# A change to a kernel

A Trainium2 kernel in raw Bass for eight cores. Each change is traced through the code before it is run; then its result is given, and at the end why.

## The inputs

From the reference program:

~~~python
D_MODEL = 1024
BATCH = 1
SEQ = 16384
DEPTH = 1
W_A = 3 * D_MODEL // 2
CONV_K = 3
CHUNK = 128
DH_B = 128
H_B = D_MODEL // DH_B
W_B = H_B * DH_B
D_FF = 4 * D_MODEL
N_PROJ = 3 * W_A + 2 * W_B + 2 * D_MODEL
LN_EPS = 1e-5
ALPHA = (2.0 * DEPTH) ** 0.25
BETA = (8.0 * DEPTH) ** -0.25
OFF_BA = 0
OFF_CA = OFF_BA + W_A
OFF_HA = OFF_CA + W_A
OFF_UB = OFF_HA + W_A
OFF_VB = OFF_UB + W_B
OFF_GA = OFF_VB + W_B
OFF_GB = OFF_GA + D_MODEL
kernel_name = "hybrid_shortconv_gmlp_deepnorm_encoder"
def setup_inputs(seed: int = 0) -> dict:
    key = jax.random.key(seed)
    ks = jax.random.split(key, 20)
    L = DEPTH
    def nrm(k, shape, scale):
        return jax.random.normal(k, shape, jnp.float32) * scale
    return {
        "x": nrm(ks[0], (BATCH, SEQ, D_MODEL), 1.0),
        "w_in": nrm(ks[1], (L, D_MODEL, N_PROJ), D_MODEL ** -0.5),
        "b_gate": nrm(ks[2], (L, 2 * D_MODEL), 0.02),
        "conv_w": nrm(ks[3], (L, CONV_K, W_A), CONV_K ** -0.5),
        "v_norm_g": 1.0 + nrm(ks[4], (L, W_B), 0.02),
        "v_norm_b": nrm(ks[5], (L, W_B), 0.02),
        "w_s": nrm(ks[6], (L, H_B, CHUNK, CHUNK), CHUNK ** -0.5),
        "b_s": 1.0 + nrm(ks[7], (L, H_B, CHUNK), 0.02),
        "w_pa": nrm(ks[8], (L, W_A, D_MODEL), W_A ** -0.5),
        "w_pb": nrm(ks[9], (L, W_B, D_MODEL), W_B ** -0.5),
        "w_o": nrm(ks[10], (L, D_MODEL, D_MODEL), BETA * D_MODEL ** -0.5),
        "ln1_g": 1.0 + nrm(ks[11], (L, D_MODEL), 0.02),
        "ln1_b": nrm(ks[12], (L, D_MODEL), 0.02),
        "w_ff1": nrm(ks[13], (L, D_MODEL, D_FF), BETA * D_MODEL ** -0.5),
        "w_ff2": nrm(ks[14], (L, D_FF, D_MODEL), BETA * D_FF ** -0.5),
        "ln2_g": 1.0 + nrm(ks[15], (L, D_MODEL), 0.02),
        "ln2_b": nrm(ks[16], (L, D_MODEL), 0.02),
    }
~~~

## The kernel

This version passes the check below. Parts that the changes do not touch are left out, as marked.

~~~python
import numpy as np
import concourse.bass as bass
import concourse.mybir as mybir
from concourse.bass_utils import run_bass_kernel_spmd
from contextlib import ExitStack
F32 = mybir.dt.float32
BF16 = mybir.dt.bfloat16
AF = mybir.ActivationFunctionType
ALU = mybir.AluOpType
NCORES = 8
D = 1024
SEQ = 16384
TOK = SEQ // NCORES
T = 1024
ST = TOK // T
# ... lines 16 to 29 left out
F2_ORDER = ("M4", "M3", "M2", "M6", "M1", "M5", "M7")
F2_PLAIN = {"M2": 0, "M5": 1}
F2_PLACE = {"M3": 0, "M4": 1, "M1": 2, "M6": 3, "M7": 4}
F2_BY_CHUNK = ("M4", "M3", "M2", "M6")
def weight_blocks():
    blocks = []
    def add(name, k0, nk, cols):
        blocks.append((name, k0, nk, cols))
# ... lines 38 to 53 left out
    for g in range(4):
        c = ((g * 256, 256),)
        p["YZ"].append((
# ... lines 57 to 63 left out
    p["F2"] = [[add("w2q" if m in F2_PLAIN else "scratch", q * 4, 4, ((0, 512),)) for q in range(4)] for m in F2_ORDER]
# ... lines 65 to 74 left out
def y_no(st, oc, name, half):
    at = ("ya", "ga", "yb", "gb").index(name)
    return st * 64 + oc * 8 + (half * 4 + at if oc == 7 else at * 2 + half)
def gate_no(st, oc, name, half):
    at = ("ga", "gb").index(name)
    return st * 32 + oc * 4 + (half * 2 + at if oc == 7 else at * 2 + half)
# ... lines 81 to 83 left out
def beats(kinds):
    return [(b, kind, b - late) for b in range(N_PAIR + 1) for kind, late in kinds if 0 <= b - late < N_PAIR]
# ... lines 86 to 90 left out
def w_no(st, kind, n):
    return st * N_W + W_SEQ.index((kind, n))
def added_no(st, kind, n):
    return st * N_3 + ADDED.index((kind, n))
def squared_no(st, kind, n):
    return st * N_3 + SQUARED.index((kind, n))
# ... lines 97 to 117 left out
    for ca in range(0 if st else 4, 12):
        for i in range(3):
            yield "third", ca, i
            if i:
                yield from side_steps(st, ca, i - 1)
        yield "conv", ca, 0
        yield from side_steps(st, ca, 2)
        for half in range(2):
            yield "b", ca, half
        yield from side_steps(st, ca, 3)
Y_ORDER = [(name, half) for name in ("ya", "ga", "yb", "gb") for half in range(2)]
Y_ORDER_END = [(name, half) for half in range(2) for name in ("ya", "ga", "yb", "gb")]
def y_steps():
    for oc in range(8):
        for name, half in (Y_ORDER_END if oc == 7 else Y_ORDER):
            yield oc, name, half
O_EARLY = ((), (("mid", 0),), (("xbf", 0), ("mid", 1)), (("xbf", 1), ("mid", 2)), (("xbf", 2), ("mid", 3)),
           (("xbf", 3),), (("mid", 4),), (("xbf", 4), ("mid", 5)))
O_LATE = {0: (("xbf", 5), ("mid", 6)), 3: (("xbf", 6), ("mid", 7)), 6: (("xbf", 7),)}
def f1_steps():
    for half in range(2):
        for fc in range(N_CONV):
            yield fc, half
F2_BANK = {"M4": 4, "M3": 0, "M2": 4, "M6": 0, "M1": 4, "M5": 0, "M7": 4}
F2_AFTER = {"M2": "M4", "M6": "M3", "M1": "M2", "M5": "M6", "M7": "M1"}
F2_SUMS = ("M2", "M6", "M1", "M5", "M7")
F2_INTO = {
    "M4": ((1, 0, 1, "first"), (0, 0, 1, "first")),
    "M3": ((0, 1, 1, "first"),),
    "M2": ((1, 0, 1, "last"), (1, 1, -1, "first")),
    "M6": ((1, 1, 1, ""),),
    "M1": ((1, 1, 1, "last"),),
    "M5": ((0, 1, 1, "last"), (0, 0, -1, "")),
    "M7": ((0, 0, 1, "last"),),
# ... lines 152 to 178 stand in the diff
O_FIRST = (2, 3, 0, 1, 4, 5, 6, 7)
O_SECOND = (2, 3, 4, 5, 6, 7, 0, 1)
O_BANKS = (3, 4, 5, 0, 3, 4, 6, 7)
O_HALO_BANKS = (2, 2, 1, 2)
SCALE_AT = {0: 1, 1: 2, 3: 3, 2: 4}
def block_uses():
    uses = {}
    for g, (lo, hi, b) in enumerate(W_PLAN["A"]):
        uses[lo] = uses[hi] = ("ch", g, 0)
        uses[b] = ("b", g, 0)
    for g, u in enumerate(W_PLAN["U"]):
        uses[u] = ("u", g, 0)
    for g, ids in enumerate(W_PLAN["YZ"]):
        for i, name in zip(ids, ("ya", "ya", "ga", "yb", "gb")):
            uses[i] = (name, g, 0)
    for g, i in enumerate(W_PLAN["F1"]):
        uses[i] = ("f1", g, 0)
    for n, ids in enumerate(W_PLAN["F2"]):
        for q, i in enumerate(ids):
            uses[i] = ("f2", n, q)
    return uses
USES = block_uses()
def build_program():
    nc = bass.Bass("TRN2", target_bir_lowering=False)
    x_d = nc.dram_tensor("x", [TOK, D], F32, kind="ExternalInput").ap()
    xh_d = nc.dram_tensor("xhT", [128, ST * 16], F32, kind="ExternalInput").ap()
    xT_d = nc.dram_tensor("xT", [ST * 1024, T], F32, kind="ExternalInput").ap()
    w0_d = nc.dram_tensor("wfirst", [2 * 1024, 512], F32, kind="ExternalInput").ap()
    wb_d = nc.dram_tensor("wblk", [NWB * 128, 2048], F32, kind="ExternalInput").ap()
    w2_d = nc.dram_tensor("w2q", [16 * 128, 2048], F32, kind="ExternalInput").ap()
    sc_d = nc.dram_tensor("scratch", [5 * 4 * 128, 2048], BF16, kind="Internal").ap()
    wg_d = nc.dram_tensor("wbig", [2 * 128, 8192], F32, kind="ExternalInput").ap()
    cv_d = nc.dram_tensor("colvecs", [128, NCV], F32, kind="ExternalInput").ap()
    wsT_d = nc.dram_tensor("wsT", [128, 1024], F32, kind="ExternalInput").ap()
# ... lines 213 to 218 left out
    with ExitStack() as es:
# ... lines 220 to 237 left out
        xhf = sb("xhf", [128, ST * 16], F32)
# ... lines 239 to 306 left out
        def landed(i):
            return 16 * sum(1 for j in range(i % NS, i + 1, NS) if j not in OPENED and BY_SP[j % NBLK] == BY_SP[i % NBLK])
        def block(st, b):
            i = st * NBLK + b
            nk, ncol = W_BLOCKS[b][2], sum(n for _, n in W_BLOCKS[b][3])
            return ring[:, i % NS, 0:nk * ncol].rearrange("p (k n) -> p k n", k=nk)
        def freed(i):
# ... lines 314 to 325 left out
            if what == "f2":
                return (pe_f2, m_no(st, F2_ORDER[g], 3) + 1) if q == 3 else (pe_fq, (st * 7 + g) * 3 + q + 1)
            return pe_y, y_no(st, 2 * g + 1, what, 1) + 1
        with nc.Block() as block_:
            @block_.tensor
            def _(e):
                def group(bank, pairs, done=None, n=512, o=0):
                    for k, (l, r) in enumerate(pairs):
# ... lines 334 to 340 left out
                def opening():
# ... lines 342 to 393 left out
                    for gi in (2, 3, 0, 1):
                        e.wait_ge(d_col, O_FIRST.index(gi) + 1)
# ... lines 396 to 399 left out
                    for gi in O_SECOND:
                        if gi >= 4:
                            e.wait_ge(d_col, O_FIRST.index(gi) + 1)
                        if gi == 7:
                            e.wait_ge(a_xh, 1)
                            e.wait_ge(d_col, 8 + O_SECOND.index(2) + 1)
# ... lines 406 to 416 left out
                    for k in range(8):
# ... lines 418 to 421 left out
                        if k < 4:
                            e.wait_ge(d_col, 8 + O_SECOND.index(bank) + 1)
                        elif k < 6:
                            e.wait_ge(d_a, O_BANKS.index(bank) + 1)
                        else:
                            e.wait_ge(d_col, 8 + O_SECOND.index(bank) + 1)
                        if k == 0:
                            e.wait_ge(a_hy, 1)
                        if k == 1:
                            e.wait_ge(d_col, 8 + O_SECOND.index(1) + 1)
# ... lines 432 to 442 left out
                def stage_a(st):
                    for kind, a, b in a_steps(st):
                        if kind == "third":
# ... lines 446 to 458 left out
                            for p in range(2):
                                if t in (0, 1):
                                    e.wait_ge(*((d_a, 4), (a_hy, 3), (a_hy, 4), (d_a, 5))[2 * t + p])
                                elif t in (24, 25):
                                    e.wait_ge(d_f2, into_done(0, "M5", bank + p))
# ... lines 464 to 471 left out
                        elif kind == "b":
# ... lines 473 to 477 left out
                            if st and ca == 0:
                                e.wait_ge(d_f2, into_done(0, "M7", 2 + half))
# ... lines 480 to 482 left out
                        elif kind == "v":
# ... lines 484 to 489 left out
                            elif tt == 0:
                                e.wait_ge(l_wide, 32 * st + 16)
                                if st:
                                    e.wait_ge(d_f2, into_done(0, "M7", 1))
# ... lines 494 to 534 left out
                def stage_y(st):
                    for oc, name, half in y_steps():
                        ids = W_PLAN["YZ"][oc // 2]
                        js = slice((oc % 2) * 128, (oc % 2 + 1) * 128)
                        hs = slice(half * 512, (half + 1) * 512)
                        bank = 2 * ("ya", "ga", "yb", "gb").index(name) + half
                        fresh = oc % 2 == 0 and half == 0
                        if name == "ya":
                            if oc == 0:
                                e.wait_ge(d_a, ab_no(st, 11, half) + 1)
                                e.wait_ge((d_m, a_gu)[half], st * 16 + 15)
                            else:
                                e.wait_ge(d_gate, gate_no(st, oc - 1, "ga", half) + 1)
# ... lines 548 to 552 left out
                        elif name == "yb":
                            if oc == 0:
                                e.wait_ge(d_bb, st * 16 + 15 + half)
                                e.wait_ge(*((d_m, st * 16 + 16), (a_gu, st * 16 + 16))[half])
                            else:
                                e.wait_ge(d_gate, gate_no(st, oc - 1, "gb", half) + 1)
# ... lines 559 to 562 left out
                        else:
                            if oc == 0 and name == "ga":
                                e.wait_ge(*((a_c, third_no(st, 11, 2) + 1), (d_ch, third_no(st, 11, 2) + 1))[half])
                            elif oc == 0:
                                e.wait_ge(d_a, ab_no(st, 11, half) + 1)
                            else:
                                e.wait_ge(a_sig, gate_no(st, oc - 1, name, half) + 1)
# ... lines 570 to 591 left out
                def half_product(st, kind, n):
# ... lines 593 to 606 left out
                        e.wait_ge(d_T, st * 4 + 4)
                        parts = [(S[:, 1, k, :], Ts[1][:, k, :]) for k in range(4)]
                    elif kind == "P7":
                        e.wait_ge(a_copy, copy_no(st, 1, n) + 1)
                        parts = [(S[:, 2, k, :], Ts[2][:, k, :]) for k in range(4)]
                    elif kind == "P4":
                        e.wait_ge(a_copy, copy_no(st, 2, n) + 1)
                        parts = [(W[:, 4 + k, 128:256], Ts[3][:, k, :]) for k in range(4)]
                    elif kind == "P5":
                        e.wait_ge(*((d_u, added_no(st, "C12", n - 2) + 1) if n >= 2 else (a_relu, f1_no(st, N_CONV - 8 + y, 1) + 1)))
                        parts = [(S[:, 0, k, :], Ts[0][:, k, :]) for k in range(4)]
                    else:
                        e.wait_ge(d_u, added_no(st, "C22", n) + 1)
                        parts = [(S[:, 3, k, :], x1T[:, 4 + k, hi]) for k in range(4)]
                    onto = kind in ("P6", "P7", "P4", "P3")
                    bank = {"P2": z, "P5": y, "P3": y}.get(kind, x)
                    for k, (l, r) in enumerate(parts):
                        i = e.matmul(ps[:, bank, :], lhsT=l, rhs=r, start=k == 0 and not onto, stop=k == 3, skip_group_check=onto)
                    i.then_inc(pe_w, 1)
                def stage_f1(st):
                    for fc, half in f1_steps():
                        n = f1_no(0, fc, half)
                        ib = W_PLAN["F1"][fc // 2]
                        W = block(st, ib)
                        if fc == 0:
                            for tt in range(half * 4, half * 4 + 4):
                                e.wait_ge(l_x1T[tt], 16 * st + 16)
                        if fc % 2 == 0 and half == 0:
                            slot_ready(st, ib)
                        if n < 8:
                            e.wait_ge(d_o, st * 8 + 4 + n // 2 + 1)
                        else:
                            e.wait_ge(a_relu, f1_no(st, 0, 0) + n - 7)
                        group(n % 8, [(W[:, kc, (fc % 2) * 128:(fc % 2 + 1) * 128], x1T[:, kc, half * 512:(half + 1) * 512]) for kc in range(8)], pe_f1)
# ... lines 641 to 647 stand in the diff
                            if m == "M1":
                                return xs1[q][:, k, ts]
                            of, half = {"M4": (16, 512), "M3": (0, 0), "M6": (0, 512), "M5": (0, 0), "M7": (16, 0)}[m]
                            return hid[:, of + 4 * q + k, half + ts.start:half + ts.stop]
                        def operands_ready(q):
                            slot_ready(st, W_PLAN["F2"][g][q])
                            if m == "M4":
                                e.wait_ge(d_hid, st * N_HID + 2 * N_CONV + (16 - N_CONV) // 2 + 2 * q + 2)
                                e.wait_ge(a_hid, squared_no(st, "C22", (16 - N_CONV) // 2 + 2 * q + 1) + 1)
                            elif m in F2_SUMS:
                                e.wait_ge(d_x, st * 20 + F2_SUMS.index(m) * 4 + q + 1)
                        def bank_ready(t):
                            if m in F2_AFTER:
                                e.wait_ge(d_f2, into_done(st, F2_AFTER[m], t))
                            else:
                                bank = F2_BANK[m] + t
                                if bank >= 6:
                                    e.wait_ge(a_relu, f1_no(st, N_CONV - 8 + bank, 1) + 1)
                                elif bank < 2:
                                    e.wait_ge(a_u, squared_no(st, "C21", N_PAIR - 2 + bank) + 1)
                                else:
                                    e.wait_ge(d_u, added_no(st, "C12" if bank < 4 else "C11", N_PAIR - 2 + bank % 2) + 1)
                        def product(q, t, k, bank, onto, c=0, n=512):
                            W = block(st, W_PLAN["F2"][g][q])
                            return e.matmul(ps[:, bank, 0:n], lhsT=left(q, k, slice(t * 128, (t + 1) * 128)), rhs=W[:, k, c:c + n],
                                            start=q == 0 and k == 0 and not onto, stop=q == 3 and k == 3, skip_group_check=onto)
                        onto = m in ("M6", "M7")
                        if m in F2_BY_CHUNK:
                            for q in range(4):
                                operands_ready(q)
                                for t in range(4):
                                    if q == 0:
                                        bank_ready(t)
                                    for k in range(4):
                                        i = product(q, t, k, F2_BANK[m] + t, onto)
                                    if q == 3:
                                        i.then_inc(pe_f2, 1)
                                if q < 3:
                                    i.then_inc(pe_fq, 1)
# ... lines 687 to 694 stand in the diff
                                pieces = ((0, 256, 0), (256, 256, 1))
                                onto = False
                                e.wait_ge(d_f2, into_done(st, "M5", 1))
                            for c, n, bank in pieces:
                                for q in range(4):
                                    if t == 0:
                                        operands_ready(q)
                                    for k in range(4):
                                        i = product(q, t, k, bank, onto, c, n)
# ... lines 704 to 709 stand in the diff
                    stage_y(st)
                    stage_o(st)
                    stage_f1(st)
                    stage_f2(st)
            @block_.scalar
            def _(e):
                def scale(ca, hc, cv):
                    e.activation(out=cv[:, 0:1024], in_=hc[:, 1:1025], func=AF.Identity, scale=colv[:, CV_CW1 + ca:CV_CW1 + ca + 1]).then_inc(a_scale, 1)
                def edge(hc):
                    e.activation(out=hc[:, 0:1], in_=hc[:, 1026:1027], func=AF.Copy).then_inc(a_edge, 1)
                def place_halo(st):
                    e.activation(out=xT[:, :, T:TH], in_=xhf[:, st * 16:(st + 1) * 16].rearrange("p (k n) -> p k n", k=8), func=AF.Copy).then_inc(a_xh, 1)
                def opening():
                    e.wait_ge(d_zero, 1)
                    e.activation(out=junk2[:], in_=regP[:, 0:8], func=AF.Copy)
                    for i in range(2):
                        e.wait_ge(l_sw[i], 16)
                        e.activation(out=ring[:, 0, i * 512:i * 512 + 256], in_=sw[:, i * 512:i * 512 + 256], func=AF.Copy).then_inc(a_cast, 1)
                    e.wait_ge(l_xh, 16)
                    place_halo(0)
                    for s in range(2):
                        for gi in (0, 2, 4, 6):
                            j, half = gi // 4, gi // 2 % 2
                            e.wait_ge((pe_o1, pe_o2)[s], gi + 1)
                            e.activation(out=hcs[2 * s + j][:, 1 + half * 512:513 + half * 512], in_=ps[:, gi, :], func=AF.Copy).then_inc(a_spill, 1)
                    e.wait_ge(l_cv, 16)
                    def halo_copy(ca):
                        e.wait_ge(pe_oh, ca + 1)
                        e.activation(out=hy[:, ca, :], in_=ps[:, O_HALO_BANKS[ca], 0:4], func=AF.Copy).then_inc(a_hy, 1)
                    def opened_edge(ca):
                        e.wait_ge(d_halo, ca + 1)
                        edge(hcs[ca])
                    e.wait_ge(p_mul, 2)
                    scale(0, hcs[0], cvs[0])
# ... lines 744 to 810 left out
                def stage_y(st):
                    for oc, name, half in y_steps():
                        if name in ("ya", "yb"):
                            continue
                        at = ("ga", "gb").index(name)
                        bank = 2 + 4 * at + half
                        e.wait_ge(pe_y, y_no(st, oc, name, half) + 1)
                        if oc == 0:
                            e.wait_ge(d_bb, st * 16 + 16)
                        else:
                            e.wait_ge(d_z, st * 16 + (oc - 1) * 2 + half + 1)
                        e.activation(out=t2[2 * at + half][:], in_=ps[:, bank, :], func=AF.Sigmoid,
                                     bias=colv[:, (CV_BGA, CV_BGB)[at] + oc:(CV_BGA, CV_BGB)[at] + oc + 1]).then_inc(a_sig, 1)
# ... lines 824 to 874 left out
                def stage_f2(st):
                    def part(tt, m):
                        e.wait_ge(d_f2, into_done(st, m, tt % 4))
                        col = 0 if tt >= 4 else 1
                        e.activation(out=st2[tt][:, 2:3], in_=st2[tt][:, col:col + 1], func=AF.Copy, scale=-1.0 / D).then_inc(a_part, 1)
                    def whole(tt, m):
# ... lines 881 to 883 left out
                        e.wait_ge(d_f2, into_done(st, m, tt % 4))
# ... lines 885 to 890 left out
                    ending = st == ST - 1
# ... lines 892 to 895 left out
                    for tt in (0, 1, 2) if ending else (0, 1, 2, 3):
                        part(tt, "M5")
                    for tt in (0, 1, 2) if ending else (0, 1, 2, 3):
                        whole(tt, "M7")
# ... lines 900 to 903 left out
                for st in range(ST):
# ... lines 905 to 908 left out
                    if st + 1 < ST:
# ... lines 910 to 912 left out
            def _(e):
# ... lines 914 to 922 left out
                def opening():
# ... lines 924 to 932 left out
                    for s in range(2):
                        for n, gi in enumerate((O_FIRST, O_SECOND)[s]):
# ... lines 935 to 967 left out
                def norm2(st, tt):
                    n = n2_no(st, tt)
                    s2 = st2[tt]
                    if n == 0:
                        e.wait_ge(l_g2, 16)
                        e.wait_ge(l_b2, 16)
                    e.wait_ge(a_sq2, n + 1)
                    e.scalar_tensor_tensor(out=rq[tt], in0=rq[tt], scalar=s2[:, 3:4], in1=g2rep, op0=ALU.add, op1=ALU.mult).then_inc(d_n1, 1)
                    e.wait_ge(a_root, n + 1)
                    e.reciprocal(out=s2[:, 21:22], in_=s2[:, 20:21]).then_inc(d_rec, 1)
                    e.wait_ge(d_rec, n + 1)
                    e.wait_ge(d_n1, n + 1)
                    e.scalar_tensor_tensor(out=rq[tt], in0=rq[tt], scalar=s2[:, 21:22], in1=b2rep, op0=ALU.mult, op1=ALU.add).then_inc(d_n2, 1)
                def form_operands(k):
                    at, earlier = pre_buffer(k)
                    b, c = raw[at], summed[at]
                    e.wait_ge(l_raw[at], 16 * earlier + 16)
                    e.tensor_tensor(out=c[:, 0, :], in0=b[:, 0, :], in1=b[:, 1, :], op=ALU.add).then_inc(d_pre, 1)
                    e.tensor_tensor(out=c[:, 1:3, :], in0=b[:, 0:2, :], in1=b[:, 2:4, :], op=ALU.add).then_inc(d_pre, 1)
                    e.wait_ge(d_pre, 4 * k + 2)
                    e.tensor_tensor(out=b[:, 2, :], in0=b[:, 2, :], in1=b[:, 1, :], op=ALU.subtract).then_inc(d_pre, 1)
                    e.tensor_tensor(out=b[:, 3, :], in0=b[:, 3, :], in1=b[:, 0, :], op=ALU.subtract).then_inc(d_pre, 1)
                def stage_a(st):
                    for kind, a, b in a_steps(st):
# ... lines 992 to 1004 left out
                        elif kind == "b":
                            a_out(st, a, b, 6 + b, t4[2 + a % 2])
                            if st == 0 and b and a in PRE_A:
                                form_operands(PRE_A[a])
                        elif kind == "tail":
                            norm2(st - 1, a)
# ... lines 1011 to 1039 left out
                def stage_y(st):
                    for oc, name, half in y_steps():
                        if name in ("ya", "yb"):
                            continue
                        at = ("ga", "gb").index(name)
                        n = gate_no(st, oc, name, half)
# ... lines 1046 to 1048 left out
                        if st == 0 and (name, half) == ("ga", 1) and oc in PRE_Y:
                            form_operands(PRE_Y[oc])
                        if name == "gb":
                            e.wait_ge(d_gate, n + 1)
                            e.tensor_tensor(out=z_sb[:, oc, half * 512:(half + 1) * 512], in0=t2[half][:], in1=t2[2 + half][:], op=ALU.add).then_inc(d_z, 1)
# ... lines 1054 to 1081 left out
                def stage_f1(st):
# ... lines 1083 to 1098 left out
                        e.wait_ge(l_slot[i % NS], landed(i))
                        W, S = block(st, ib), Ss[n % 2]
                        if n >= 2:
                            e.wait_ge(pe_w, w_no(st, "P3", n - 2) + 1)
                        a11, a12, a21, a22 = W[:, 0:4, 0:128], W[:, 4:8, 0:128], W[:, 0:4, 128:256], W[:, 4:8, 128:256]
                        done = (st * N_PAIR + n) * 4
                        e.tensor_tensor(out=S[:, 0], in0=a21, in1=a22, op=ALU.add).then_inc(d_S, 1)
                        e.tensor_tensor(out=S[:, 2], in0=a11, in1=a21, op=ALU.subtract).then_inc(d_S, 1)
                        e.wait_ge(d_S, done + 1)
                        e.tensor_tensor(out=S[:, 1], in0=S[:, 0], in1=a11, op=ALU.subtract).then_inc(d_S, 1)
                        e.wait_ge(d_S, done + 3)
                        e.tensor_tensor(out=S[:, 3], in0=a12, in1=S[:, 1], op=ALU.subtract).then_inc(d_S, 1)
                    def add(kind, n, product, i, u, bank, copied):
                        e.wait_ge(pe_w, w_no(st, product, n) + 1)
                        e.wait_ge(a_copy, copy_no(st, i, n) + 1)
                        if kind != "C12" and n:
                            e.wait_ge(a_hid, squared_no(st, kind, n - 1) + 1)
                        e.tensor_tensor(out=u[:], in0=ps[:, bank, :], in1=copied, op=ALU.add).then_inc(d_u, 1)
                    for fc, half in f1_steps():
                        n = f1_no(0, fc, half)
                        e.wait_ge(a_relu, f1_no(st, fc, half) + 1)
                        r = t2[n % 4]
                        e.tensor_tensor(out=hid[:, fc, half * 512:(half + 1) * 512], in0=r[:], in1=r[:], op=ALU.mult).then_inc(d_hid, 1)
                        ln1(st, O_LATE.get(n, ()))
                        if st == 0 and n in PRE_F:
                            form_operands(PRE_F[n])
                        if n in AFF_AT:
                            affine(AFF_AT[n])
                        for i in T_AT.get(n, ()):
                            form_T(i)
                        if n == 20:
                            form_S(0)
                    for b in range(N_PAIR + 1):
                        if b:
# ... lines 1133 to 1138 stand in the diff
                            add("C12", b - 1, "P3", 1, u12, 2 + (b - 1) % 2, copy2[(b - 1) % 2])
                            e.wait_ge(d_u, added_no(st, "C12", b - 1) + 1)
# ... lines 1141 to 1148 stand in the diff
                        e.wait_ge(pe_f2, m_no(st, m, t) + 1 + more)
                        for j, (rows, col, sign, when) in enumerate(f2_into(st, m, t)):
                            tt = 4 * rows + t
                            r = rq[tt][:, col * 512 + c:col * 512 + c + w]
                            if when == "first":
                                e.wait_ge(d_aff, st * 8 + tt + 1)
                            elif j == 0:
                                e.wait_ge(d_f2, into_done(st, m, 0) - len(f2_into(st, m, 0)))
                            bank = c // 256 if w == 256 else F2_BANK[m] + t
                            e.scalar_tensor_tensor(out=r, in0=r, scalar=ALPHA if when == "first" else 1.0, in1=ps[:, bank, 0:w], op0=ALU.mult, op1=ALU.add if sign > 0 else ALU.subtract,
                                                   accum_out=st2[tt][:, col:col + 1] if when == "last" and w == 512 else None).then_inc(d_f2, 1)
                    def lo(k):
                        return hid[:, k:k + 4, 0:512]
                    def hi(k):
                        return hid[:, k:k + 4, 512:1024]
                    def sums(m, out, a, b, op):
                        for q in range(4):
                            e.tensor_tensor(out=out(q), in0=a(4 * q), in1=b(4 * q), op=op).then_inc(d_x, 1)
                        return st * 20 + 4 * F2_SUMS.index(m) + 4
                    def stats(col, c, w, o, done):
                        e.wait_ge(d_f2, done)
                        e.bn_stats(out=st2[3][:, o:o + 6], in_=rq[3][:, col * 512 + c:col * 512 + c + w]).then_inc(d_st2, 1)
                    e.wait_ge(d_hid, st * N_HID + N_HID)
                    e.wait_ge(a_hid, st * N_3 + N_3)
                    e.wait_ge(pe_w, st * N_W + N_W)
                    done = sums("M2", lambda q: xs[q], hi, lambda k: hi(16 + k), ALU.add)
                    e.wait_ge(d_x, done)
                    done = sums("M6", lambda q: hi(4 * q), hi, lo, ALU.subtract)
                    done = sums("M1", lambda q: xs1[q], lo, lambda k: hi(16 + k), ALU.add)
                    for t in range(4):
                        into("M4", t)
                    for t in range(4):
                        into("M3", t)
                    e.wait_ge(d_x, done)
                    done = sums("M5", lambda q: lo(4 * q), lo, lambda k: lo(16 + k), ALU.add)
                    e.wait_ge(d_x, done)
                    sums("M7", lambda q: lo(16 + 4 * q), lambda k: lo(16 + k), lambda k: hi(16 + k), ALU.subtract)
                    for t in range(4):
                        into("M2", t)
                    for t in range(4):
                        into("M6", t)
                    for t in range(4):
                        into("M1", t)
                        if t:
# ... lines 1193 to 1209 stand in the diff
                    into("M7", 3, 256, 256, 1)
# ... lines 1211 to 1217 stand in the diff
                    n = n2_no(st, 3)
                    e.wait_ge(a_root, n + 1)
                    e.reciprocal(out=s2[:, 21:22], in_=s2[:, 20:21]).then_inc(d_rec, 1)
                    e.wait_ge(d_rec, n + 1)
                    for k, (c, w) in enumerate(((0, 512), (512, 256), (768, 256))):
                        e.wait_ge(d_n1, n + min(k, 1) + 1)
                        e.scalar_tensor_tensor(out=tile[:, c:c + w], in0=tile[:, c:c + w], scalar=s2[:, 21:22], in1=b2rep[:, c:c + w], op0=ALU.mult, op1=ALU.add).then_inc(d_n2, 1)
                opening()
                for st in range(ST):
                    stage_a(st)
                    stage_y(st)
                    stage_o(st)
                    stage_f1(st)
                    stage_f2(st)
            @block_.gpsimd
            def _(e):
                def load_first(s, c):
                    k0, n = W_PIECES[s][c]
                    o = (k0 % 4) * 512
                    r0 = s * 1024 + k0 * 128
                    e.dma_start(out=ring[:, 3 * s + k0 // 4, o:o + n * 512], in_=w0_d[r0:r0 + n * 128, :].rearrange("(p k) n -> p (k n)", k=n)).then_inc(l_w0[s][c], 16)
                def load_xT(st, kc):
                    r0 = st * 1024 + kc * 128
                    e.dma_start(out=xT[:, kc, 0:T], in_=xT_d[r0:r0 + 128, :]).then_inc(l_xT[kc], 16)
                def load_block(i):
                    if i >= ST * NBLK or BY_SP[i % NBLK]:
                        return
                    nk, ncol = W_BLOCKS[i % NBLK][2], sum(n for _, n in W_BLOCKS[i % NBLK][3])
                    b = i % NBLK
                    if i >= NS:
                        e.wait_ge(*freed(i - NS))
                    if W_BLOCKS[b][0] == "w2q":
                        _, g, q = USES[b]
                        source = w2_by_part[q][:, :, F2_PLAIN[F2_ORDER[g]], :]
# ... lines 1252 to 1263 left out
                def opening():
# ... lines 1265 to 1276 left out
                    for s in range(2):
                        for n, gi in enumerate(g for g in (O_FIRST, O_SECOND)[s] if g % 2):
                            j, half = gi // 4, gi // 2 % 2
                            c = hcs[2 * s + j][:, 1 + half * 512:513 + half * 512]
                            e.wait_ge(d_col, 8 * s + (O_FIRST, O_SECOND)[s].index(gi) + 1)
# ... lines 1282 to 1320 left out
                def stage_y(st):
                    o = st * NBLK + NS
                    for oc, name, half in y_steps():
                        if oc % 2 and half:
                            pa0, pa1, ga, pb, gb = W_PLAN["YZ"][oc // 2]
# ... lines 1326 to 1330 left out
                        if st == 0 and (name, half) == ("ga", 1) and oc in RAW_Y:
                            load_raw(RAW_Y[oc])
# ... lines 1333 to 1341 left out
                def stage_f1(st):
                    o = st * NBLK + NS
                    for fc, half in f1_steps():
# ... lines 1345 to 1347 left out
                        if st == 0 and f1_no(0, fc, half) in RAW_F:
                            load_raw(RAW_F[f1_no(0, fc, half)])
                    for n in range(N_PAIR):
                        load_block(o + W_PLAN["F1"][N_CONV // 2 + n])
                        if st == 0 and n in RAW_PAIR:
                            load_raw(RAW_PAIR[n])
                def stage_f2(st):
                    for b in W_PLAN["F2"][F2_ORDER.index("M2")]:
                        load_block(st * NBLK + b)
                    if st + 1 < ST:
# ... lines 1358 to 1360 left out
                    for b in W_PLAN["F2"][F2_ORDER.index("M5")]:
                        load_block(st * NBLK + b)
                    if st + 1 < ST:
# ... lines 1364 to 1366 left out
                for st in range(ST):
# ... lines 1368 to 1373 left out
            def _(e):
# ... lines 1375 to 1380 left out
                e.dma_start(out=colv[:], in_=cv_d).then_inc(l_cv, 16)
                e.wait_ge(pe_b, 8)
                e.wait_ge(d_a, 4)
                e.dma_start(out=wsf, in_=wsT_d).then_inc(l_wsf, 16)
                e.dma_start(out=bsr, in_=bs_d.broadcast_to([128, 1024])).then_inc(l_bsr, 16)
                def store_operands(k):
                    at, _ = pre_buffer(k)
                    cols = slice(k % 4 * 512, k % 4 * 512 + 512)
                    e.wait_ge(d_pre, 4 * k + 4)
                    e.dma_start(out=sc_by_part[:, 0:2, k // 4, cols], in_=raw[at][:, 2:4]).then_inc(l_sc[at], 16)
                    e.dma_start(out=sc_by_part[:, 2:5, k // 4, cols], in_=summed[at]).then_inc(l_sc[at], 16)
                for st in range(ST):
                    for kind, a, b in a_steps(st):
                        if kind == "tail":
                            e.wait_ge(d_n2, n2_no(st - 1, a) + 1)
                            store(st - 1, a).then_inc(l_y[a], 16)
                        elif kind == "b" and b and st == 0 and a in PRE_A:
                            store_operands(PRE_A[a])
                        elif kind == "su" and (a, b) == (0, 1):
                            for tt in range(8):
                                e.wait_ge(a_vn, st * 8 + tt + 1)
                                e.dma_start(out=rq[tt], in_=x_d[st * T + tt * 128:st * T + (tt + 1) * 128, :]).then_inc(l_x[tt], 16)
                    if st:
                        e.wait_ge(d_mid, st * 8)
                        e.wait_ge(a_sq2, st * 8)
                    else:
                        e.wait_ge(a_cast, 2)
                        e.wait_ge(d_cast, 2)
                    e.dma_start(out=g1[:, 0:1024], in_=g1_d.broadcast_to([128, 1024])).then_inc(l_g1, 16)
                    e.wait_ge(d_a, ab_no(st, 10, 1) + 1)
                    e.dma_start(out=b1[:, 0:1024], in_=b1_d.broadcast_to([128, 1024])).then_inc(l_b1, 16)
                    for k in PRE_Y.values() if st == 0 else ():
                        store_operands(k)
                    for tt in range(8):
                        e.wait_ge(d_xbf, st * 8 + tt + 1)
                        e.dma_start(out=x1T[:, :, tt * 128:(tt + 1) * 128], in_=xbt[tt % 3], transpose=True).then_inc(l_x1T[tt], 16)
                    if st == 0:
                        for k in (12, 13, 14):
                            store_operands(k)
                    for g, m in enumerate(F2_ORDER):
                        for q in range(4) if m in F2_PLACE else ():
                            i = st * NBLK + W_PLAN["F2"][g][q]
                            r0 = (F2_PLACE[m] * 4 + q) * 128
                            if (st, m, q) == (0, "M4", 2):
                                store_operands(15)
                            elif (st, m, q) == (0, "M4", 3):
                                for at, sets in enumerate(PRE_SETS):
                                    e.wait_ge(l_sc[at], 32 * len(sets))
                            e.wait_ge(*freed(i - NS))
                            e.dma_start(out=ring[:, i % NS, :], in_=sc_d[r0:r0 + 128, :]).then_inc(l_fslot[i % NS], 16)
                        if (st, m) == (0, "M3"):
                            e.dma_start(out=g2rep, in_=g2_d.broadcast_to([128, 1024])).then_inc(l_g2, 16)
                            e.dma_start(out=b2rep, in_=b2_d.broadcast_to([128, 1024])).then_inc(l_b2, 16)
                    for tt in (4, 5, 6, 7) if st + 1 < ST else (4, 5, 6, 7, 0, 1, 2):
                        e.wait_ge(d_n2, n2_no(st, tt) + 1)
                        store(st, tt).then_inc(l_y[tt], 16)
                    if st + 1 == ST:
                        for k, (c, n) in enumerate(((0, 512), (512, 256), (768, 256))):
                            e.wait_ge(d_n2, n2_no(st, 3) + k + 1)
                            store(st, 3, c, n).then_inc(l_y[3 + k], 16)
                for tt in range(8):
                    e.wait_ge(l_y[tt], 48 if tt in (4, 5) else 32)
    return nc
_NC_CACHE = {}
def _pieces(m, pieces):
    n = m.shape[1]
    return np.concatenate([m[k0 * 128:(k0 + c) * 128].reshape(c, 128, n).transpose(1, 0, 2).reshape(c * 128, n) for k0, c in pieces], axis=0)
def _host_layout(x, conv_w, b_gate, v_norm_g, v_norm_b, w_s, b_s, ln1_g, ln1_b):
    xs = np.ascontiguousarray(x[0])
    cvs = np.concatenate([
        conv_w[0].reshape(3, 12, 128).transpose(2, 0, 1).reshape(128, 36),
        b_gate[0].reshape(16, 128).T,
        v_norm_g[0].reshape(8, 128).T,
        v_norm_b[0].reshape(8, 128).T,
        ln1_g[0].reshape(8, 128).T,
# ... lines 1456 to 1463 left out
    for c in range(NCORES):
# ... lines 1465 to 1467 left out
        for st in range(ST):
            g0 = c * TOK + st * T
            rows.append(_pieces(xpad[g0 + 1:g0 + T + 1].T, PIECES))
            halos.append(np.stack([xpad[g0 + T + 1], xpad[g0]], axis=1).reshape(8, 128, 2).transpose(1, 0, 2).reshape(128, 16))
        per_core.append((xc, np.concatenate(rows, axis=0), np.ascontiguousarray(np.concatenate(halos, axis=1))))
    return cvs, wsT, bsrow, per_core
def _block_layout(mats):
    wblk = np.zeros((NWB, 128, 2048), np.float32)
    for i, (name, k0, nk, cols) in enumerate(W_BLOCKS[:NWB]):
# ... lines 1477 to 1486 left out
def kernel(x, w_in, b_gate, conv_w, v_norm_g, v_norm_b, w_s, b_s, w_pa, w_pb, w_o,
# ... lines 1488 to 1495 left out
    shared = {
        "wblk": _block_layout({"w_in": w_in[0], "w_pa": w_pa[0], "w_pb": w_pb[0], "w_ff1": w_ff1[0]}),
        "w2q": _quarters(w_ff2[0]),
        "wfirst": np.concatenate([_pieces(np.concatenate([w_in[0][:, o + 256 * s:o + 256 * s + 256] for o in (OFF_CA, OFF_HA)], axis=1), p) for s, p in enumerate(W_PIECES)], axis=0),
# ... lines 1500 to 1504 left out
    for c in range(NCORES):
# ... lines 1506 to 1509 left out
        in_maps.append(m)
# ... lines 1511 to 1513 left out
~~~

## The check

Each version is built for the chip and then run in the instruction-level simulator with its race detector on. The run must end, and the outputs must be finite and agree with the reference within bounds. A version can fail by a data race, a semaphore race, a deadlock, NaN or inf, wrong values, a read of memory that it has not written, or a refusal by the build. The simulator fills memory that was never written with NaN and refuses most reads of bytes that still belong to an earlier tile. The race detector takes semaphore waits and drains, with what follows from them, as order. Queue order serves between TensorE's matmuls and transposes, except in the row-tile case below; on another engine it does not order a compute instruction's write after an earlier compute instruction's read, whatever the distance. It also counts as data races, when nothing orders them, two engines on one PSUM bank and 32-partition quadrant, reads included; two matmuls from different row tiles of one tiling mode into one bank and quadrant; and two Pool instructions in which different Q7 cores both read or both write the same 16 partitions, the cores being counted from each operand's start partition. A wait on an engine's compute instruction covers its earlier compute instructions. Most reads of SBUF or PSUM bytes last written under another tensor's name are refused, padding included.

## Change 1, to the kernel above

~~~diff
--- before.py
+++ after.py
@@ -152,27 +152,32 @@
 }
 def f2_into(st, m, t):
     return F2_INTO[m] + (((0, 0, 1, ""),) if (st, m, t) == (ST - 1, "M1", 3) else ())
+def f2_order(st):
+    order = [(m, t) for m in F2_ORDER for t in range(4)]
+    if st == ST - 1:
+        order.remove(("M5", 3))
+        order.insert(-1, ("M5", 3))
+    return order
 def into_done(st, m, t):
     n = sum(4 * len(v) for v in F2_INTO.values()) * st
-    for other in F2_ORDER[:F2_ORDER.index(m)]:
-        n += sum(len(f2_into(st, other, u)) for u in range(4))
-    return n + sum(len(f2_into(st, m, u)) for u in range(t + 1))
+    order = f2_order(st)
+    return n + sum(len(f2_into(st, *step)) for step in order[:order.index((m, t)) + 1])
 def m_no(st, m, t):
-    return st * 28 + F2_ORDER.index(m) * 4 + t
+    return st * 28 + f2_order(st).index((m, t))
 PRE_A = {5: 0, 7: 1, 9: 2, 11: 3}
-PRE_Y = {oc: 4 + oc for oc in range(8)}
-PRE_F = {2: 12, 9: 13}
-PRE_BEAT = {2: 14, 7: 15}
+PRE_Y = {oc: 4 + oc for oc in range(7)}
+PRE_F = {2: 11, 8: 12, 21: 13}
+PRE_BEAT = {3: 14, 6: 15}
 RAW_A = {7: 2, 9: 3, 11: 4}
 RAW_Y = {oc: 5 + oc for oc in range(8)}
-RAW_F = {0: 13, 20: 14}
-RAW_PAIR = {3: 15}
+RAW_F = {15: 13}
+RAW_PAIR = {0: 14, 3: 15}
 PRE_SETS = ((0, 2, 4, 7, 10), (1, 3, 5, 8, 11, 13, 14, 15), (6, 9, 12))
 def pre_buffer(k):
     at = [k in sets for sets in PRE_SETS].index(True)
     return at, PRE_SETS[at].index(k)
 AFF_AT = {8: 0, 9: 1, 10: 2, 11: 3}
-AFF_BEAT = {1: 4, 3: 5, 4: 6, 5: 7}
+AFF_BEAT = {1: 4, 2: 5, 4: 6, 5: 7}
 T_AT = {14: (0, 1), 17: (2, 3)}
 def n2_no(st, tt):
     return st * 8 + (tt - 4 if tt >= 4 else tt + 4)
@@ -641,7 +646,8 @@
                     for kind, n in W_SEQ[:-2]:
                         half_product(st, kind, n)
                 def stage_f2(st):
-                    for g, m in enumerate(F2_ORDER):
+                    late = []
+                    def make(g, m):
                         def left(q, k, ts):
                             if m == "M2":
                                 return xs[q][:, k, ts]
@@ -687,8 +693,8 @@
                                 if (m, q) == ("M4", 0):
                                     for kind, n in W_SEQ[-2:]:
                                         half_product(st, kind, n)
-                            continue
-                        for t in range(4):
+                            return
+                        def tile(t, onto):
                             bank_ready(t)
                             pieces = ((0, 512, F2_BANK[m] + t),)
                             if (st, m, t) == (ST - 1, "M7", 3):
@@ -704,6 +710,15 @@
                                     if t == 3 and q < 3 and c + n == 512:
                                         i.then_inc(pe_fq, 1)
                                 i.then_inc(pe_f2, 1)
+                        for t in range(4):
+                            if (st, m, t) == (ST - 1, "M7", 3):
+                                late[0](3, False)
+                            if (st, m, t) == (ST - 1, "M5", 3):
+                                late.append(tile)
+                            else:
+                                tile(t, onto)
+                    for g, m in enumerate(F2_ORDER):
+                        make(g, m)
                 opening()
                 for st in range(ST):
                     stage_a(st)
@@ -1133,6 +1148,8 @@
                             add("C22", b - 1, "P5", 2, u22, 2 + (b - 1) % 2, copy3)
                         if b < N_PAIR:
                             add("C11", b, "P2", 0, u11, 4 + b % 2, copy1)
+                        if st == 0 and b in PRE_BEAT:
+                            form_operands(PRE_BEAT[b])
                         if b in AFF_BEAT:
                             affine(AFF_BEAT[b])
                         if b:
@@ -1141,8 +1158,6 @@
                             e.scalar_tensor_tensor(out=hid[:, N_CONV + 2 * (b - 1), 512:1024], in0=u12[:], scalar=0.0, in1=u12[:], op0=ALU.max, op1=ALU.mult).then_inc(d_hid, 1)
                         if b + 1 < N_PAIR:
                             form_S(b + 1)
-                        if st == 0 and b in PRE_BEAT:
-                            form_operands(PRE_BEAT[b])
                 def stage_f2(st):
                     ending = st == ST - 1
                     def into(m, t, c=0, w=512, more=0):
@@ -1193,17 +1208,20 @@
                             norm2(st, 3 + t)
                     into("M5", 0)
                     norm2(st, 7)
-                    for t in range(1, 4):
+                    for t in range(1, 3):
                         into("M5", t)
                     if not ending:
+                        into("M5", 3)
                         for t in range(4):
                             into("M7", t)
                         return
-                    stats(1, 0, 512, 6, into_done(st, "M5", 3))
                     for t in range(3):
                         into("M7", t)
                         if t:
                             norm2(st, t - 1)
+                    into("M5", 3)
+                    stats(1, 0, 512, 6, into_done(st, "M5", 3))
+                    norm2(st, 2)
                     s2, tile = st2[3], rq[3]
                     into("M7", 3, 0, 256)
                     stats(0, 0, 256, 0, into_done(st, "M7", 3))
@@ -1211,7 +1229,6 @@
                     stats(0, 256, 256, 12, into_done(st, "M7", 3) + 1)
                     e.wait_ge(d_st2, 3)
                     e.bn_aggr(out=s2[:, 18:20], in_=s2[:, 0:18]).then_inc(d_agg, 1)
-                    norm2(st, 2)
                     e.wait_ge(d_agg, 1)
                     for c in (0, 512):
                         e.scalar_tensor_tensor(out=tile[:, c:c + 512], in0=tile[:, c:c + 512], scalar=s2[:, 18:19], in1=g2rep[:, c:c + 512], op0=ALU.subtract, op1=ALU.mult).then_inc(d_n1, 1)
~~~

### Trace

1. Hunks in order.
   - Tables: `f2_order(st)` moves ("M5", 3) to just before ("M7", 3) in the last stage. `into_done` and `m_no` follow it; they index `d_f2` and `pe_f2`. PRE_Y loses oc 7; PRE_F, PRE_BEAT, RAW_F, RAW_PAIR and AFF_BEAT move. PRE_SETS is unchanged.
   - TensorE `stage_f2`: the body becomes `make(g, m)`, with `tile(t, onto)` and a list `late`. Banks 0 to 7, `pe_f2`, `pe_fq`.
   - DVE beats: `form_operands(PRE_BEAT[b])` moves earlier within a beat. `raw`, `summed`, `d_pre`.
   - DVE `stage_f2`: `into("M5", 3)` and `stats(1, ...)` move behind M7 0..2, and `norm2(st, 2)` moves ahead of the split M7. rq[3], `d_f2`, `d_st2`.
   - No hunk touches the SP block or the gpsimd block.

2. f2_order. The base list has 28 entries: M4 0-3, M3 4-7, M2 8-11, M6 12-15, M1 16-19, M5 20-23, M7 24-27. For the last st, entry 23 is removed, and `order.insert(-1, ("M5", 3))` puts it before the final element. The tail becomes M7 0 (23), M7 1 (24), M7 2 (25), M5 3 (26), M7 3 (27). Before that stage the order is the old one, and `n` still counts whole stages, so the offsets are unaltered.

3. Does TensorE issue in that order? For M5 in the last st, t = 0..2 call `tile`, and t = 3 runs `late.append(tile)`. For M7, t = 0..2 run, then at t = 3 `late[0](3, False)` runs before `tile(3, onto)`. The `tile` stored belongs to the M5 call of `make`, so its g, m and `left` are M5's. M5 is not in `onto = m in ("M6", "M7")`, so False is the old flag. The `pe_f2` numbers agree with `m_no`.

4. Does the late M5 tile still find its operands and bank? Bank 0 + 3 = 3; `bank_ready(3)` waits `into_done(st, "M6", 3)`. `operands_ready` runs only at t == 0, which ran in the M5 pass on the same engine. M7 0..2 use banks 4..6. The split M7 3 uses banks 0 and 1 after `into_done(st, "M5", 1)`, already retired by DVE. `pe_fq` is incremented at t == 3, M5's first and then M7's, the old order. No fault here.

5. Does DVE match? `range(1, 3)` does M5 1 and 2; then M7 0..2; then `into("M5", 3)`, `stats(1, ...)`, `norm2(st, 2)`, and the split M7. The `d_f2` increments follow step 2's order. The split M7 3 reads rq[3] columns 0 to 511, which M5 3 changed through its (0, 0, -1) entry. `stats` waits `d_f2` up to `into_done(st, "M5", 3)`, and M5 3's two increments are the latest then, so that write is finished. `norm2(st, 2)` needs `a_sq2` from ScalarE, whose `whole(2, "M7")` waits M7 2 and not M5 3. No cycle in the printed lines.

6. Operand formation order. `form_operands(k)` waits `d_pre` at 4k + 2, so k must run 0..15 in sequence. PRE_A gives 0..3. PRE_Y is now {0: 4, ..., 6: 10}. PRE_F gives 11 at n = 2, 12 at n = 8, 13 at n = 21. PRE_BEAT gives 14 at beat 3 and 15 at beat 6. The sequence is complete on DVE, with 4 increments each, 64 in all.

7. Who stores each formed operand to `scratch`? Only `store_operands` in the SP block:
   - `elif kind == "b" and b and st == 0 and a in PRE_A`: k = 0..3.
   - `for k in PRE_Y.values() if st == 0 else ()`: before the change 4..11; now 4..10.
   - `for k in (12, 13, 14)`: literal and unchanged.
   - `if (st, m, q) == (0, "M4", 2): store_operands(15)`.
   Question: where is k = 11 stored? It left PRE_Y for PRE_F, and PRE_F's values are not iterated by SP. No printed line stores it.

8. Count the semaphore. `pre_buffer(11)` gives at = 1, position 4 in (1, 3, 5, 8, 11, 13, 14, 15). Each store makes two DMAs of 16 on `l_sc[at]`, so 32 per operand. The M4 q = 3 branch on SP waits `e.wait_ge(l_sc[at], 32 * len(sets))`. For set 1 that is 32 * 8 = 256. The stored members are 1, 3, 5, 8, 13, 14, 15, seven at most, 224. The wait can never be met. Sets 0 (5 members, 160) and 2 (3 members, 96) are complete.

9. Is the stop earlier? `raw[1]` is refilled by `load_raw(13)` at RAW_F n = 15; its body is left out. The store DMA of the preceding occupant reads `raw[at][:, 2:4]`, and its completion shows in `l_sc`, since the Trainium skill on DMA says a DMA's data is settled only at its semaphore's full count. A refill of position 5 would thus be expected to wait for five stores, 160, while only 1, 3, 5, 8 give 128. If so, gpsimd stops at f1 step 15, `l_raw[1]` for k = 13 never arrives, and DVE stops in `form_operands(13)` at n = 21. SP then stops in `store_operands(13)` on `d_pre` 56. If the hidden wait is weaker, step 8's wait still stops SP at M4 q = 3.

10. Could a read of unwritten scratch come first? Operand 11 lies in quarter 11 // 4 = 2. SP loads M4 q = 2 just after `store_operands(15)`, before the wait of step 8. Under the expected refill wait SP never reaches it, for `store_operands(13)` comes first in its queue. Only with a weaker hidden wait would that load read bytes never written.

11. Remaining places. AFF_BEAT 3 → 2 for tile 5 and the earlier PRE_BEAT position lie in beats after n = 21, so DVE does not reach them if it stops at k = 13. `form_operands(12)` at n = 8 uses `raw[2]`, loaded by RAW_Y at oc 7; its predecessor 9 is still stored through PRE_Y. Forming 11 at n = 2 reads `raw[1]` filled at oc 6, whose predecessor 8 is also stored; nothing overwrites it before n = 15. No race appears in the printed lines ahead of the stop.

12. Weighing. The reordering of M5 3 is consistent on TensorE, DVE and in the counters. The fault is operand 11: formed but never stored, so `l_sc[1]` reaches at most 224 against 256, on every schedule, and most likely blocks already at the refill for 13. The forecast is a deadlock; an unwritten read of scratch quarter 2 ranks second, and depends on an unseen line.

Verdict before the run: it deadlocks (chance of passing: 2 in 100).

### Result

The version deadlocked.

~~~text
DeadlockException: Deadlock detected!
simulate(): machine quiescent with 5 timeline(s) still parked — deadlock:
  Core 0: PL waits for SP, SP waits for DVE, DVE waits for PL.
  Core 0: PL is stuck at I-10347 (EventSemaphore, just before kernel.py:1280): l_sc1 (Sem154) is 128 and must be >= 160. SP I-10674 (DMACopy, kernel.py:1407) would add 16, but comes 1 instruction after I-10673, where SP is stuck; 5 more instructions would add to it.
  Core 0: SP is stuck at I-10673 (EventSemaphore, just before kernel.py:1407): d_pre (Sem238) is 52 and must be >= 56. DVE I-8681 (TensorTensor, kernel.py:1000) would add 1, but comes 1 instruction after I-8680, where DVE is stuck; 11 more instructions would add to it.
  Core 0: DVE is stuck at I-8680 (EventSemaphore, just before kernel.py:1000): l_raw1 (Sem151) is 80 and must be >= 96. PL I-10348 (DMACopy, kernel.py:1280) would add 16, but comes 1 instruction after I-10347, where PL is stuck; 2 more instructions would add to it.
  Core 0: ACT is stuck at I-6948 (EventSemaphore, just before kernel.py:862): d_u (Sem242) is 0 and must be >= 1. DVE I-8692 (TensorTensor, kernel.py:1131) would add 1, but comes 12 instructions after I-8680, where DVE is stuck; 59 more instructions would add to it.
  Core 0: PE is stuck at I-2407 (EventSemaphore, just before kernel.py:629): a_copy (Sem212) is 1 and must be >= 2. ACT I-6951 (Activation, kernel.py:852) would add 1, but comes 3 instructions after I-6948, where ACT is stuck; 58 more instructions would add to it.
~~~

## Trying a fix

Step 8, with the refill wait that step 9 expected: the message's l_sc1 at 128 against 160 is the missing store of operand 11; d_pre at 52 against 56 and l_raw1 at 80 against 96 are operand 13 waiting behind it. SP has to store 11 after its x1T transposes, since DVE forms it only at f1 step 2.

~~~diff
--- before.py
+++ after.py
@@ -1433,5 +1433,5 @@
                         e.dma_start(out=x1T[:, :, tt * 128:(tt + 1) * 128], in_=xbt[tt % 3], transpose=True).then_inc(l_x1T[tt], 16)
                     if st == 0:
-                        for k in (12, 13, 14):
+                        for k in (11, 12, 13, 14):
                             store_operands(k)
                     for g, m in enumerate(F2_ORDER):
~~~

SP now stores 0 to 15 once each: l_sc1 reaches 160 before the refill for 13 and 256 before M4 q = 3. Operand 11 needs only d_pre 48, and the transposes ahead of it need DVE's f1 step 6, which does not wait for that store. What remains is a fault hidden behind the stop: the shifted beats for 14 and 15, the earlier affine, or the late M5 3. The printed lines show none. Chance of passing: 88 in 100.

The patched version passed the check.

The patched version passed; it was not run on a chip. The patch cures the fault and gives up no part of the change. One word in the try is too strong: "has to store 11 after its x1T transposes" holds only for tiles 0 to 3, as f1's half 0 waits `range(half * 4, half * 4 + 4)`. A store between the transposes of tiles 3 and 4 would do too. No hunk was tested alone.

## Why change 1 failed

The deciding rule comes from the code and the message: a wait needs increments that can still be issued. Before the change `PRE_Y` held `7: 11`, so `PRE_Y.values()` handed operand 11 to SP; the literal `(12, 13, 14)` and the separate `store_operands(15)` completed the list. The change moved 11 to `PRE_F`, whose values SP does not iterate, and left the literal as it was.

A chip would hang as well: the Trainium skill on debugging hangs names unsatisfiable semaphore waits as a cause. That is not run.

The trace in hindsight. The forecast of the first run was right. Step 7 decided it: it went through the `store_operands` calls and found none for 11. Step 8 found the later wait that would also fail, and step 9 predicted the stop reported.

Step 9 rested on a left-out line, the wait of `load_raw`; the message settles it. Step 10's unwritten read of `scratch` was not reached; the patched version stores 11 and does not have it. The reordering of ("M5", 3), examined in steps 2 to 5, was not reached by the failing run; the patched version keeps that order and passes.

To carry over. When a change moves an entry from one schedule table to another, list every loop or literal that consumes each table, on all engines, and recount that each item is still formed, stored and loaded once, against the waits that count those stores.
